# A change to a kernel

A Trainium2 kernel in raw Bass. Each change is traced through the code before it is run; then its result is given, and at the end why.

## The inputs

From the reference program:

~~~python
D_MODEL = 1024
BATCH = 1
SEQ = 512
DEPTH = 2
MEM_LEN = 256
NORM_EPS = 1e-6
RWKV_HEADS = 8
RWKV_HEAD_DIM = 64
RWKV_WIDTH = RWKV_HEADS * RWKV_HEAD_DIM
DECAY_LORA = 64
ICLR_LORA = 64
GATE_LORA = 128
RWKV_IN = 3 * RWKV_WIDTH + 2 * DECAY_LORA + 2 * ICLR_LORA + GATE_LORA
RWKV_SPLITS = [RWKV_WIDTH, 2 * RWKV_WIDTH, 3 * RWKV_WIDTH,
               3 * RWKV_WIDTH + 2 * DECAY_LORA,
               3 * RWKV_WIDTH + 2 * DECAY_LORA + 2 * ICLR_LORA]
SGU_WIDTH = D_MODEL // 2
SGU_GROUPS = 4
SGU_GROUP_DIM = SGU_WIDTH // SGU_GROUPS
SGU_CHUNK = 128
AB_IN = RWKV_IN + 2 * SGU_WIDTH
AB_OUT = RWKV_WIDTH + SGU_WIDTH
DIFF_HEADS = 8
DIFF_HEAD_DIM = 64
DIFF_V_DIM = 2 * DIFF_HEAD_DIM
DIFF_QK_WIDTH = DIFF_HEADS * 2 * DIFF_HEAD_DIM
DIFF_V_WIDTH = DIFF_HEADS * DIFF_V_DIM
DIFF_IN = 2 * DIFF_QK_WIDTH + DIFF_V_WIDTH
Q_BLOCK = 128
CROSS_HEADS = 4
CROSS_HEAD_DIM = D_MODEL // CROSS_HEADS
D_FF = 2816
CONV_WIDTH = 3
N_EVEN = (DEPTH + 1) // 2
N_ODD = DEPTH // 2
~~~

The reference program's inputs, by name, type and shape:

~~~text
x: float32 [1, 512, 1024]
mem: float32 [1, 256, 1024]
mem_norm: float32 [1024]
mix_norm: float32 [2, 1024]
cross_norm: float32 [2, 1024]
ffn_norm: float32 [2, 1024]
ab_w_in: float32 [1, 1024, 2944]
ab_shift_prev: float32 [1, 1920]
ab_shift_next: float32 [1, 1920]
rwkv_w0: float32 [1, 2, 512]
rwkv_w2: float32 [1, 2, 64, 512]
rwkv_a0: float32 [1, 2, 512]
rwkv_a2: float32 [1, 2, 64, 512]
rwkv_g2: float32 [1, 128, 512]
rwkv_k_k: float32 [1, 512]
rwkv_k_a: float32 [1, 512]
rwkv_r_k: float32 [1, 8, 64]
rwkv_out_gain: float32 [1, 8, 64]
sgu_v_gain: float32 [1, 512]
sgu_w_s: float32 [1, 4, 128, 128]
sgu_b: float32 [1, 4, 128]
ab_w_out: float32 [1, 1024, 1024]
diff_w_in: float32 [1, 1024, 3072]
diff_q_gain: float32 [1, 64]
diff_k_gain: float32 [1, 64]
diff_lambda_q1: float32 [1, 64]
diff_lambda_k1: float32 [1, 64]
diff_lambda_q2: float32 [1, 64]
diff_lambda_k2: float32 [1, 64]
diff_out_gain: float32 [1, 128]
diff_w_out: float32 [1, 1024, 1024]
cross_wq: float32 [2, 1024, 1024]
cross_wkv: float32 [2, 1024, 2048]
cross_q_gain: float32 [2, 256]
cross_k_gain: float32 [2, 256]
cross_wo: float32 [2, 1024, 1024]
ffn_w_up: float32 [2, 1024, 5632]
ffn_conv_w: float32 [2, 3, 5632]
ffn_conv_b: float32 [2, 5632]
ffn_w_down: float32 [2, 2816, 1024]
~~~

## The kernel

This version passes the check below. Parts that the changes do not touch are left out, as marked.

~~~python
import math
import concourse.bass as bass
from concourse import mybir
F32 = mybir.dt.float32
F32R = mybir.dt.float32r
ALU = mybir.AluOpType
ACT = mybir.ActivationFunctionType
AX = mybir.AxisListType
P = 128
D = 1024
DC = D // P
SEQ = 512
# ... lines 13 to 20 left out
CH = 64
NCH = SEQ // CH
# ... lines 23 to 46 left out
MASKS = ["LT", "UT", "UTI", "LTI", "T1f", "T1b", "U1f", "U1b"] + [f"X{d}{j}" for d in "fb" for j in range(2, 7)]
RK = {m: (i * CH, CH) for i, m in enumerate(MASKS)}
RK["bones"] = (len(MASKS) * CH, P)
RK["reset"] = (len(MASKS) * CH + P, SEQ)
RK["ident2"] = (len(MASKS) * CH + P + SEQ, HD)
RK_W = len(MASKS) * CH + P + SEQ + HD
# ... lines 53 to 55 left out
    def sig(self, instruction, by=1):
# ... lines 57 to 59 left out
def build(nc, a, out):
    sems = {}
    def S(name):
        if name not in sems:
            sems[name] = nc.alloc_semaphore(name)
        return sems[name]
# ... lines 66 to 78 left out
    X = sb("X", [P, NT, D], 0)
# ... lines 80 to 102 left out
    names5 = ["GBR", "GKA", "GKR", "AI", "UU"]
    U5 = {n: sb(n, [P, 2, 8, CH], r3 + 4096 * i) for i, n in enumerate(names5)}
    GBR, GKA, GKR, AI, UU = (U5[n] for n in names5)
    TT = sb("TT", [P, 2, 8, CH], r3 + 20480)
    XX = sb("XX", [P, 2, 8, CH], r3 + 24576)
# ... lines 108 to 161 left out
    PS = nc.alloc_psum_tensor("PS", [P, 8, BANK], F32)
# ... lines 163 to 168 left out
    plan, use = [], {}
# ... lines 170 to 173 left out
    def gemm(name, w, groups, k0, k1, nb, late=False):
        widths = [nb] * len(groups) if isinstance(nb, int) else nb
        slabs = list(range(k0, k1, 4))
        order = [(gi, k) for gi in range(len(groups)) for k in slabs]
        if late:
            order = [(gi, k) for k in reversed(slabs) for gi in range(len(groups))]
        g_list = [([], n, sum(widths[:gi])) for gi, n in enumerate(widths)]
        for gi, k in order:
# ... lines 182 to 246 left out
    def split_hi(A, upto):
        while A.split < min(upto, len(plan)):
# ... lines 249 to 252 left out
            A.e.activation(part(WHI[i % 3], i), part(WRAW[i % 2], i), ACT.Copy).then_inc(S("w_hi"), 1)
# ... lines 254 to 261 left out
    def gemm_pe(T, name, hi, lo, tokens_out=True, nt=SEQ, operand=None, beside=None):
        e = T.e
        for i, gi, si in sorted((i, gi, si) for gi, g in enumerate(gemms[name]) for si, (i, _, _) in enumerate(g[0])):
# ... lines 265 to 305 left out
    banks_before, before = {}, {0: None, 4: None}
# ... lines 307 to 321 left out
    def norm_act_back(A, tag, nt, gain, hi, b0=0):
        e = A.e
        for k in range(DC):
            e.wait_ge(*at(tag, "tp", k + 1))
            e.activation(hi(k)[:, 0:nt * P], PS[:, b0 + k % 4, 0:nt * P], ACT.Copy,
# ... lines 327 to 343 left out
    def square_tile_act(A, name, tag):
        def evac(gi, b, n):
            if gi == 1:
# ... lines 347 to 349 left out
                A.e.activation(SQ[:, :], X[:, b, :], ACT.Square, accum_out=SM[:, b:b + 1]).then_inc(sem(tag, "sq"), 1)
# ... lines 351 to 358 left out
    def scale_tile_dve(V, tag, t):
        V.e.wait_ge(*at(tag, "rstd", t + 1))
        V.e.tensor_scalar(XN[:, t, :], X[:, t, :], SM[:, 8 + t:9 + t], None, ALU.mult).then_inc(sem(tag, "xn"), 1)
# ... lines 362 to 385 left out
    def add_residual(V, name):
        def evac(gi, b, n):
            o = X[:, b, gi * 512:gi * 512 + 512]
            V.e.tensor_tensor(o, o, PS[:, bank_base(name, gi) + b, :], ALU.add).then_inc(sem(name, "ev"), 1)
        return evac
    def group_sums_dve(V, tok, sq, t, w, ready=None):
# ... lines 392 to 396 left out
        V.mine(e.tensor_reduce(SM[:, 32 + t * n:32 + t * n + n], sq[:, :].rearrange("p (g w) -> p g w", w=w),
                               AX.X, ALU.add))
# ... lines 399 to 420 left out
    def head_sums_act(A, name, dst, sums):
        def evac(gi, b, n):
# ... lines 423 to 427 left out
            A.e.activation(dst(gi, b), PS[:, b, :], ACT.Copy).then_inc(sem(name, "ev"), 1)
# ... lines 429 to 449 left out
    def turn_split_act(A):
        for k in range(DC):
            A.e.wait_ge(*at("dq", "ttp", k + 1))
            for c in range(2):
                r = slice(DHD * c, DHD * c + DHD)
                i = A.e.activation(QF[r, k, c, :], PS[r, 4 + k % 4, :], ACT.Copy,
                                   scale=COLS[r, COL["diff_q_gain"]:COL["diff_q_gain"] + 1])
            i.then_inc(sem("dq", "tev"), 1)
    def turn_act(A, tag, dst, nt, gain, b0=4):
        for k in range(DC):
            A.e.wait_ge(*at(tag, "ttp", k + 1))
            A.e.activation(dst(k), PS[:, b0 + k % 4, 0:nt * P], ACT.Copy, scale=gain(k))\
# ... lines 462 to 466 left out
    def zf_act(A):
        def evac(gi, b, n):
            c = gi * 4 + b
            A.e.activation(ZS[c][:, :], PS[:, b, :], ACT.Copy, scale=SM[:, 200 + c:201 + c]).then_inc(S("zf_main"), 1)
# ... lines 471 to 485 left out
    def zu_beside_act(A):
        def beside(s):
            if s == 0:
# ... lines 489 to 492 left out
                A.e.activation(WST[:, :, :], PS[:, 4, :].rearrange("p (g q) -> p g q", g=4), ACT.Copy).then_inc(S("wst"), 1)
# ... lines 494 to 539 left out
        prep_tanh_act(e, 0, 0, 6)
        prep_tanh_act(e, 0, 1, 4)
        prep_exp_act(e, 0)
    def rw0_dve(V):
        e = V.e
        e.wait_ge(S("w_lo"), fence)
        prep_sum_dve(V, 0)
        e.wait_ge(*at("zu", "done", 4))
        prep_scale_dve(V, 0)
    def zv_act(A):
        def evac(gi, b, n):
            A.e.activation(VG[:, b, :], PS[:, b, :], ACT.Gelu_apprx_tanh).then_inc(sem("zv", "ev"), 1)
            A.e.wait_ge(*at("zv", "ev", b + 1))
            if b > 0:
                A.e.wait_ge(S("sgu_sq"), b)
            A.e.activation(SQ1[:, :], VG[:, b, :], ACT.Square, accum_out=SM[:, b:b + 1]).then_inc(S("sgu_sq"), 1)
        return evac
    def zv_dve(V):
        e = V.e
        def scale(t):
            e.wait_ge(S("sgu_rstd"), t + 1)
            e.tensor_scalar(VG[:, t, :], VG[:, t, :], SM[:, 8 + t:9 + t], None, ALU.mult).then_inc(S("sgu_vg"), 1)
        def evac(gi, b, n):
            e.wait_ge(S("sgu_sq"), b + 1)
            e.tensor_scalar(SM[:, 4 + b:5 + b], SM[:, b:b + 1], 1.0 / 512, EPS, ALU.mult, ALU.add)\
                .then_inc(S("sgu_var"), 1)
            if b > 0:
                scale(b - 1)
            if b == NT - 1:
                scale(b)
        return evac
    def mix0_act(A):
        e = A.e
        for t in range(NT):
            e.wait_ge(S("rw0_vtp"), t + 1)
            e.activation(VTK[:, t, :], PS[:, 4 + t, :], ACT.Copy).then_inc(S("rw0_vtk"), 1)
        for g in range(SGU_G):
            e.wait_ge(S("sgu_b"), g + 1)
            e.activation(HHI[4 + g][:, :], BT[g % 2][:, :], ACT.Copy).then_inc(S("sgu_hi"), 1)
    def sgu_pool(G):
        for t in range(NT):
            G.e.wait_ge(S("sgu_var"), t + 1)
            G.e.tensor_tensor(SM[:, 8 + t:9 + t], SM[:, 4 + t:5 + t], SM[:, 16:17], ALU.pow).then_inc(S("sgu_rstd"), 1)
    def mix0_dve(V):
        e = V.e
        def low_part(g):
            e.wait_ge(S("sgu_hi"), g + 1)
            e.tensor_tensor(HLO[4 + g][:, :], BT[g % 2][:, :], HHI[4 + g][:, :].bitcast(F32), ALU.subtract)\
                .then_inc(S("sgu_lo"), 1)
        for g in range(SGU_G):
            e.wait_ge(S("sgu_mm"), g + 1)
            if g >= 2:
                e.wait_ge(S("sgu_lo"), g - 1)
            b = BT[g % 2]
            V.mine(e.scalar_tensor_tensor(b[:, :].rearrange("p (n q) -> p n q", n=NT),
                                          PS[:, 4 + g, :].rearrange("p (n q) -> p n q", n=NT), col("sgu_v_gain", g),
                                          SGUB[:, g, :].unsqueeze(1).to_broadcast([P, NT, P]), ALU.mult, ALU.add))
            V.wait_mine()
            e.tensor_tensor(b[:, :], b[:, :], UG[:, g, :], ALU.mult).then_inc(S("sgu_b"), 1)
            if g >= 1:
                low_part(g - 1)
        low_part(SGU_G - 1)
    def mix0_pe(T):
        e = T.e
        e.wait_ge(S("wst"), 1)
        e.wait_ge(S("p_lorafree"), 2)
        for t in range(NT):
            for j in range(NJ):
                mm = e.transpose(PS[:, 4 + t, j * P:j * P + P], ZS[ZV + j][:, t * P:t * P + P], ident)
            mm.then_inc(S("rw0_vtp"), 1)
        e.wait_ge(S("sgu_vg"), NT)
        for g in range(SGU_G):
            e.wait_ge(S("rw0_vtk"), g + 1)
            for n in range(NT):
                mm = e.matmul(PS[:, 4 + g, n * P:n * P + P], VG[:, n, g * P:g * P + P], WST[:, g, :], start=True, stop=True)
            mm.then_inc(S("sgu_mm"), 1)
    LV = 5
    STEPS = NCH - 1
    M_LT, M_UT = ("LT", "UT"), ("UT", "LT")
    M_INC = ("UTI", "LTI")
# ... lines 620 to 625 stand in the diff
        return PS[:, b:b + 2, c0:c0 + n]
    def units(tile):
        return tile.rearrange("p (b t) k -> p b t k", b=2)
    def mask8(name):
        return rk(name).unsqueeze(1).to_broadcast([P, 8, CH])
    def mask24(name):
        return rk(name).unsqueeze(1).unsqueeze(1).to_broadcast([P, 2, NT, CH])
    def lora_pe(e, j, which, b0):
        for d in range(2):
            mm = e.matmul(PS[:, b0 + d, :], WL2[half(d), which, j * P:j * P + P], ZS[ZW + which][half(d), :],
                          start=True, stop=True)
        mm.then_inc(S("p_lora"), 1)
    def gram_pe(T, j):
        e = T.e
        ar = AR[j % 2]
        e.wait_ge(S("p_fm"), j + 1)
        if j > 0:
            e.wait_ge(S("p_rfree"), j)
        for d in range(2):
            for t in range(NT):
                for hh in range(2):
                    for x in range(2):
                        mm = e.matmul(PS[xs(x), 4 + hh, (d * NT + t) * CH:(d * NT + t) * CH + CH],
                                      ar[half(hh), d, 0, chunk(t, x)], BET[half(hh), d, chunk(t, x)], start=True, stop=True)
        mm.then_inc(S("p_a"), 1)
        for l, d, b in ((BET, 0, 6), (BET, 1, 0), (KAP, 0, 4), (KAP, 1, 6)):
            if l is KAP:
                e.wait_ge(S("p_afree" if d == 0 else "p_bfree"), 2 * j + (2 if d == 0 else 1))
            elif j > 0:
                e.wait_ge(S("p_yfree" if d == 0 else "p_pfree"), j)
            for t in range(NT):
                for hh in range(2):
                    for x in range(2):
                        mm = e.matmul(PS[xs(x), b + hh, t * P:t * P + P].rearrange("p (s k) -> p s k", s=2),
                                      l[half(hh), d, chunk(t, x)], ar[half(hh), d, 0:2, chunk(t, x)], start=True, stop=True)
            mm.then_inc(S("p_g"), 1)
    def chain_pe(e, j, i):
        if i == 1:
            e.wait_ge(S("p_pt"), j + 1)
            e.wait_ge(S("p_qfree"), j + 1)
            e.wait_ge(S("p_rt"), j + 1)
            e.wait_ge(S("p_yfree"), j + 1)
        else:
            e.wait_ge(S("c_state"), j * (STEPS - 1) + i - 1)
        o = ((i, i - 1), (NCH - 1 - i, NCH - i))
        if i < STEPS:
            for d in range(2):
                for hh in range(2):
                    mm = e.matmul(PS[half(hh), 4, d * HD:d * HD + HD], PT[half(hh), d, o[d][0], :],
                                  QT[half(hh), d, o[d][1], :], start=True, stop=True)
            mm.then_inc(S("c_mm"), 1)
        if i > 1:
            e.wait_ge(S("c_yfree"), j * STEPS + i - 1)
        for d in range(2):
            slot = d if i < NCH // 2 else 1 - d
            for hh in range(2):
                mm = e.matmul(PS[half(hh), 5, slot * CH:slot * CH + CH], QT[half(hh), d, o[d][1], :],
                              RT[half(hh), d, o[d][0] * CH:o[d][0] * CH + CH], start=True, stop=True)
        mm.then_inc(S("c_y"), 1)
    def chain_dve(e, j, i):
        if i < STEPS:
            e.wait_ge(S("c_mm"), j * (STEPS - 1) + i)
            s = QT[:, :, :, :].rearrange("p d c v -> p (d c) v")[:, i:16 - i:15 - 2 * i, :]
            e.tensor_tensor(s, s, PS[:, 4, 0:2 * HD].rearrange("p (d v) -> p d v", d=2), ALU.add).then_inc(S("c_state"), 1)
        e.wait_ge(S("c_y"), j * STEPS + i)
        lo, hi = min(i, NCH - 1 - i), max(i, NCH - 1 - i)
        y = YL[:, j, :].rearrange("p (c t) -> p c t", t=CH)[:, lo:hi + 1:hi - lo, :]
        e.tensor_tensor(y, y, PS[:, 5, 0:2 * CH].rearrange("p (d t) -> p d t", d=2), ALU.add).then_inc(S("c_yfree"), 1)
    def side_pe(T, j, s):
        e = T.e
        if s == 1:
            e.wait_ge(S("p_gfree"), 2 * (j + 1))
            for d in range(2):
                mm = e.matmul(PS[:, 6, :], rk("bones"), TMP[0][:, d, :], start=(d == 0), stop=(d == 1))
            mm.then_inc(S("p_bonmm"), 1)
        elif s == 2:
            if j + 1 < NJ:
                e.wait_ge(S("p_bonfree"), j + 1)
                lora_pe(e, j + 1, 0, 6)
        elif s == 3:
            if j + 1 < NJ:
                e.wait_ge(S("p_lorafree"), 2 * j + 3)
                lora_pe(e, j + 1, 1, 6)
        elif s == 4:
            if j + 1 < NJ:
                e.wait_ge(S("p_lorafree"), 2 * j + 4)
            else:
                e.wait_ge(S("p_bonfree"), j + 1)
            for d in range(2):
                for t in range(NT):
                    for hh in range(2):
                        mm = e.transpose(PS[:, 6 + hh, (d * NT + t) * HD:(d * NT + t) * HD + HD],
                                         AR[j % 2][half(hh), d, 0, t * P:t * P + P], KC[half(hh), HD * hh:HD * hh + HD])
            mm.then_inc(S("p_tok"), 1)
        elif s in (5, 6):
            e.wait_ge(S("p_tokfree"), 3 * j + s - 4)
            for d in range(2):
                for t in range(NT):
                    mm = e.transpose(PS[:, 6 + d, t * P:t * P + P], (BET, KAP)[s - 5][:, d, t * P:t * P + P], ident)
            mm.then_inc(S("p_tok"), 1)
        elif s == 8:
            e.wait_ge(S("p_tokfree"), 3 * j + 3)
            for d in range(2):
                for u in range(8):
                    hh, t = divmod(u, NT)
                    for x in range(2):
# ... lines 732 to 737 stand in the diff
        for lv in range(LV):
            for d in range(2):
                e.wait_ge(S(f"p_u{d}"), j * (LV + 1) + lv + 1)
                if lv == 0 and d == 0:
# ... lines 742 to 751 stand in the diff
                chain_pe(e, j - 1, 2 * lv)
            for d in range(2):
                e.wait_ge(S("p_xm"), 2 * (j * LV + lv) + d + 1)
                if lv == 0:
# ... lines 756 to 772 stand in the diff
                    e.wait_ge(S("p_gfree"), 2 * j + 1)
                chain_pe(e, j - 1, 2 * lv + 1)
        for d in range(2):
            e.wait_ge(S(f"p_u{d}"), (j + 1) * (LV + 1))
# ... lines 777 to 783 stand in the diff
            for t in range(NT):
                for x in range(2):
                    for hh in range(2):
                        mm = e.matmul(PS[half(hh), b + x, col0 + t * CH:col0 + t * CH + CH], l(d, hh, t, x), r(d, hh, t, x),
                                      start=first == "each" or first == "bank" and t == 0,
                                      stop=last == "each" or last == "bank" and t == NT - 1)
            return mm
        v = lambda d, hh, t, x: VTK[xs(x), t, j * P + HD * hh:j * P + HD * hh + HD]
        w = lambda d, hh, t, x: WU[d][xs(x), hh * NT + t, 0:HD]
        uu = lambda d, hh, t, x: WU[d][xs(x), hh * NT + t, HD:P]
        gbr = lambda d, hh, t, x: GBR[xs(x), d, hh * NT + t, :]
        gkr = lambda d, hh, t, x: GKR[xs(x), d, hh * NT + t, :]
        bp = lambda d, hh, t, x: BPD[xs(x), d, t, HD * hh:HD * hh + HD]
        kp = lambda d, hh, t, x: KPD[xs(x), d, t, HD * hh:HD * hh + HD]
        tail(6, 0, 0, v, gkr, "bank", "")
        tail(6, 0, 1, v, gkr, "", "")
        if j > 0:
            e.wait_ge(S("c_yfree"), j * STEPS)
        for d in range(2):
            e.wait_ge(S("p_wuc"), 2 * j + d + 1)
            mm = tail(4, d * 256, d, w, gbr, "each", "each")
        mm.then_inc(S("p_r"), 1)
        tail(6, 0, 0, uu, gbr, "", "")
        tail(6, 0, 1, uu, gbr, "", "bank").then_inc(S("p_y"), 1)
        tail(0, 0, 0, w, bp, "each", "each")
        tail(0, 256, 1, w, bp, "each", "each").then_inc(S("p_p"), 1)
        for d in range(2):
            for t in range(NT):
                for l, r, first in ((bp, uu, True), (kp, v, False)):
                    for x in range(2):
                        for hh in range(2):
                            mm = e.matmul(PS[half(hh), 2 + x, d * 256 + t * CH:d * 256 + t * CH + CH], l(d, hh, t, x),
                                          r(d, hh, t, x), start=first, stop=not first)
        mm.then_inc(S("p_q"), 1)
    def chain_end_pe(T):
        for i in range(1, NCH):
            chain_pe(T.e, NJ - 1, i)
        T.e.wait_ge(S("c_yfree"), NJ * STEPS)
    def prep_tanh_act(e, j, which, b0):
        if which == 0:
            if j > 0:
                e.wait_ge(S("p_bonmm"), j)
        e.wait_ge(S("p_lora"), 2 * j + which + 1)
        if which == 1 and j > 0:
            e.wait_ge(S("p_fm"), j)
        for d in range(2):
            n = d * NJ + j
            i = e.activation(TMP[which][:, d, :], PS[:, b0 + d, :], ACT.Tanh, scale=0.5,
                             bias=SM[:, 216 + 8 * which + n:217 + 8 * which + n])
        i.then_inc(S("p_lorafree"), 1)
    def prep_exp_act(e, j):
        e.wait_ge(S("p_c"), j + 1)
        e.activation(TMP[3][:, :, :], TMP[3][:, :, :], ACT.Exp).then_inc(S("p_e"), 1)
        e.activation(TMP[0][:, :, :], TMP[2][:, :, :], ACT.Exp).then_inc(S("p_e"), 1)
        e.wait_ge(S("p_e"), 3 * j + 2)
        e.activation(TMP[2][:, :, :], TMP[2][:, :, :], ACT.Exp, scale=-1.0).then_inc(S("p_e"), 1)
    def side_act(A, j, s):
        e = A.e
        if s == 1:
            e.wait_ge(S("p_bonmm"), j + 1)
            e.activation(BON[j][:, :], PS[:, 6, :], ACT.Copy).then_inc(S("p_bonfree"), 1)
        elif s in (2, 3):
            if j + 1 < NJ:
                prep_tanh_act(e, j + 1, s - 2, 6)
        elif s == 4:
            e.wait_ge(S("p_tok"), 3 * j + 1)
            for d in range(2):
                i = e.activation(units(AXT[:, d, :, 0:HD]),
                                 banks2(6, d * 256, 256).rearrange("p b (t k) -> p b t k", k=HD), ACT.Copy)
            i.then_inc(S("p_tokfree"), 1)
        elif s in (5, 6):
            e.wait_ge(S("p_tok"), 3 * j + s - 3)
            for d in range(2):
                i = e.activation((BPD, KPD)[s - 5][:, d, :, :], PS[:, 6 + d, :].rearrange("p (t k) -> p t k", k=P), ACT.Copy)
            i.then_inc(S("p_tokfree"), 1)
        elif s == 7:
            if j + 1 < NJ:
                prep_exp_act(e, j + 1)
        elif s == 8:
            for d in range(2):
                e.wait_ge(S("p_x0"), 2 * j + d + 1)
                e.activation(AXT[:, d, :, HD:P], PS[:, 6 + d, :].rearrange("p (u k) -> p u k", k=HD), ACT.Copy)\
                    .then_inc(S("p_ax"), 1)
    def pair_act(A, j):
        e = A.e
        for lv in range(LV):
# ... lines 870 to 880 stand in the diff
            e.wait_ge(S("p_wu"), 2 * j + d + 1)
            e.activation(WU[d][:, :, :], PS[:, 2 * d:2 * d + 2, :].rearrange("p b (u k) -> p (b u) k", k=P), ACT.Copy)\
                .then_inc(S("p_wuc"), 1)
        e.wait_ge(S("p_y"), j + 1)
        e.activation(YL[:, j, :].rearrange("p (t x i) -> p t x i", t=NT, x=2),
                     banks2(6, 0, 256).rearrange("p x (t i) -> p t x i", i=CH), ACT.Copy).then_inc(S("p_yfree"), 1)
        e.wait_ge(S("p_q"), j + 1)
        if j > 0:
            e.wait_ge(S("c_y"), j * STEPS)
        for d in range(2):
            i = e.activation(QT[:, d, :, :].rearrange("p (t x) v -> p t x v", x=2),
                             banks2(2, d * 256, 256).rearrange("p x (t v) -> p t x v", v=HD), ACT.Copy)
        i.then_inc(S("p_qfree"), 1)
    def ecl(d, j):
        o = (128 if d == 0 else 64) + j * NCH
        return SM[:, o:o + NCH]
    def prep_sum_dve(V, j):
        e = V.e
        e.wait_ge(S("p_lorafree"), 2 * j + 1)
        V.mine(e.tensor_scalar(TMP[0][:, :, :], TMP[0][:, :, :], -0.5 * DECAY, -0.5 * DECAY, ALU.mult, ALU.add))
        e.wait_ge(S("p_lorafree"), 2 * j + 2)
        V.mine(e.tensor_scalar(TMP[1][:, :, :], TMP[1][:, :, :], 0.5, 0.5, ALU.mult, ALU.add))
        V.wait_mine()
        V.mine(e.tensor_tensor_scan(TMP[2][:, 0, :], rk("reset"), TMP[0][:, 0, :], 0.0, ALU.mult, ALU.add))
        V.mine(e.tensor_tensor_scan(TMP[2][:, 1, ::-1], rk("reset"), TMP[0][:, 1, ::-1], 0.0, ALU.mult, ALU.add))
        V.wait_mine()
        e.tensor_tensor(TMP[3][:, :, :], TMP[2][:, :, :], TMP[0][:, :, :], ALU.subtract).then_inc(S("p_c"), 1)
    def both(ap):
        return ap.unsqueeze(1).to_broadcast([P, 2, SEQ])
    def prep_scale_dve(V, j):
        e = V.e
        r, k, kk, ar = both(ZS[ZR + j][:, :]), both(ZS[ZK + j][:, :]), both(KK[:, j, :]), AR[j % 2]
        e.wait_ge(S("p_e"), 3 * j + 1)
        e.scalar_tensor_tensor(ar[:, :, 0, :], kk, -1.0, TMP[3][:, :, :], ALU.mult, ALU.mult)
        e.wait_ge(S("p_e"), 3 * j + 2)
        V.mine(e.tensor_tensor(ar[:, :, 1, :], r, TMP[0][:, :, :], ALU.mult))
        for d, last in ((0, CH - 1), (1, 0)):
            V.mine(e.tensor_copy(ecl(d, j), TMP[0][:, d, last::CH]))
        e.wait_ge(S("p_e"), 3 * j + 3)
        V.wait_mine()
        V.mine(e.tensor_scalar(TMP[3][:, :, :], TMP[1][:, :, :], col("rwkv_k_a", j), SM[:, 232 + j:233 + j], ALU.mult, ALU.add))
        if j > 0:
            e.wait_ge(S("p_tok"), 3 * j)
        V.mine(e.tensor_tensor(BET[:, :, :], kk, TMP[1][:, :, :], ALU.mult))
        V.wait_mine()
        V.mine(e.tensor_tensor(TMP[3][:, :, :], TMP[3][:, :, :], k, ALU.mult))
        V.wait_mine()
        e.scalar_tensor_tensor(TMP[0][:, :, :], TMP[3][:, :, :], col("rwkv_r_k", j), r, ALU.mult, ALU.mult)
        e.tensor_tensor(BET[:, :, :], BET[:, :, :], TMP[2][:, :, :], ALU.mult)
        e.tensor_tensor(KAP[:, :, :], TMP[3][:, :, :], TMP[2][:, :, :], ALU.mult).then_inc(S("p_fm"), 1)
    def part2(b, s):
        return PS[:, b:b + 2, :].rearrange("p b (t s k) -> p b t s k", s=2, k=CH)[:, :, :, s, :]
    def gram_dve(V, j):
        e = V.e
        e.wait_ge(S("p_a"), j + 1)
        for d in range(2):
            e.tensor_tensor(units(AI[:, d, :, :]), banks2(4, d * 256, 256).rearrange("p b (t k) -> p b t k", k=CH),
                            mask24(M_LT[d]), ALU.mult).then_inc(S("p_afree"), 1)
        for d, b in ((0, 6), (1, 0)):
            e.wait_ge(S("p_g"), 4 * j + d + 1)
            V.mine(e.tensor_tensor(units(UU[:, d, :, :]), part2(b, 0), mask24(M_U1[d]), ALU.mult))
            e.tensor_tensor(units(GBR[:, d, :, :]), part2(b, 1), mask24(M_INC[d]), ALU.mult).then_inc(S("p_bfree"), 1)
        e.wait_ge(S("p_afree"), 2 * j + 2)
        for d in range(2):
            V.mine(e.tensor_tensor(AI[:, d, :, :], AI[:, d, :, :], mask8("ident2"), ALU.add))
            V.wait_mine()
            e.tensor_tensor(UU[:, d, :, :], UU[:, d, :, :], mask8("ident2"), ALU.add).then_inc(S(f"p_u{d}"), 1)
        for d in range(2):
            e.tensor_tensor(TT[:, d, :, :], AI[:, d, :, :], mask8(M_T1[d]), ALU.mult).then_inc(S("p_tt"), 1)
    def gram_k_dve(V, j):
        e = V.e
        for d, b in ((0, 4), (1, 6)):
            e.wait_ge(S("p_g"), 4 * j + d + 3)
            e.tensor_tensor(units(GKA[:, d, :, :]), part2(b, 0), mask24(M_UT[d]), ALU.mult)
            e.tensor_tensor(units(GKR[:, d, :, :]), part2(b, 1), mask24(M_INC[d]), ALU.mult).then_inc(S("p_gfree"), 1)
    def tail_dve(V, j):
        e = V.e
        e.wait_ge(S("p_r"), j + 1)
        for d in range(2):
            i = e.tensor_tensor(RT[:, d, :].rearrange("p (t x i) -> p t x i", t=NT, x=2),
                                banks2(4, d * 256, 256).rearrange("p x (t i) -> p t x i", i=CH),
                                AR[j % 2][:, d, 1, :].rearrange("p (t x i) -> p t x i", t=NT, x=2), ALU.add)
        i.then_inc(S("p_rfree"), 1)
        e.wait_ge(S("p_p"), j + 1)
        for d in range(2):
            i = e.tensor_tensor(PT[:, d, :, :].rearrange("p (t x) v -> p t x v", x=2),
                                banks2(0, d * 256, 256).rearrange("p x (t v) -> p t x v", v=HD),
                                rk("ident2").unsqueeze(1).unsqueeze(1).to_broadcast([P, NT, 2, HD]), ALU.add)
        i.then_inc(S("p_pfree"), 1)
    def decay_dve(V, j):
        e = V.e
        e.wait_ge(S("p_rfree"), j + 1)
        e.wait_ge(S("p_pfree"), j + 1)
        for d, (lo, hi, back) in enumerate(((1, NCH, -1), (0, NCH - 1, 1))):
            prev = ecl(d, j)[:, lo + back:hi + back].unsqueeze(2).to_broadcast([P, NCH - 1, HD])
            p = PT[:, d, lo:hi, :]
            i = e.tensor_tensor(p, p, prev, ALU.mult)
            if d == 1:
                i.then_inc(S("p_pt"), 1)
            r = RT[:, d, lo * CH:hi * CH].rearrange("p (c t) -> p c t", t=CH)
            i = e.tensor_tensor(r, r, prev, ALU.mult)
            if d == 1:
                i.then_inc(S("p_rt"), 1)
    def pair_dve(V, j):
        e = V.e
        gram_dve(V, j)
# ... lines 987 to 994 stand in the diff
                    decay_dve(V, j - 1)
            for s in (2 * lv, 2 * lv + 1):
                if j > 0 and 1 <= s <= STEPS:
                    chain_dve(e, j - 1, s)
            if lv == 2 and j + 1 < NJ:
                prep_sum_dve(V, j + 1)
            if lv == 3 and j + 1 < NJ:
                prep_scale_dve(V, j + 1)
        tail_dve(V, j)
    def chain_end_dve(V):
        e = V.e
        e.wait_ge(S("p_yfree"), NJ)
        decay_dve(V, NJ - 1)
        for i in range(1, NCH):
            chain_dve(e, NJ - 1, i)
    def fin_pe(T):
        e = T.e
        for j in range(NJ):
            e.wait_ge(S("f_sq"), j + 1)
            e.matmul(PS[:, j, :], rk("bones"), YQ[j][:, :], start=True, stop=True).then_inc(S("f_mm"), 1)
            e.matmul(PS[:, 4 + j, :], WL2[:, 2, j * P:j * P + P], ZS[ZG][:, :], start=True, stop=True)\
                .then_inc(S("f_mm"), 1)
        e.wait_ge(S("f_norm"), NJ)
        e.wait_ge(S("f_gate"), NJ)
    def fin_act(A):
        e = A.e
        for j in range(NJ):
            e.activation(YQ[j][:, :], YL[:, j, :], ACT.Square).then_inc(S("f_sq"), 1)
        for j in range(NJ):
            e.wait_ge(S("f_mm"), 2 * j + 1)
            e.activation(YQ[4 + j][:, :], PS[:, j, :], ACT.Sqrt, scale=1.0 / HD, bias=SM[:, 25:26])\
                .then_inc(S("f_norm"), 1)
            e.wait_ge(S("f_mm"), 2 * j + 2)
            e.activation(YQ[j][:, :], PS[:, 4 + j, :], ACT.Copy).then_inc(S("f_gate"), 1)
        split_hi(A, fence + 2)
        for j in range(NJ):
            e.wait_ge(S("f_out"), j + 1)
            e.activation(HHI[j][:, :], YQ[4 + j][:, :], ACT.Copy).then_inc(S("f_hi"), 1)
    def fin_dve(V):
        e = V.e
        for j in range(NJ):
            V.mine(e.tensor_tensor(BON[j][:, :], BON[j][:, :], ZS[ZV + j][:, :], ALU.mult))
        for j in range(NJ):
            y = YQ[4 + j]
            e.wait_ge(S("f_norm"), j + 1)
            V.mine(e.reciprocal(y[:, :], y[:, :]))
            V.wait_mine()
            V.mine(e.tensor_tensor(y[:, :], y[:, :], YL[:, j, :], ALU.mult))
            V.wait_mine()
            V.mine(e.scalar_tensor_tensor(y[:, :], y[:, :], col("rwkv_out_gain", j), BON[j][:, :], ALU.mult, ALU.add))
            V.wait_mine()
            e.wait_ge(S("f_gate"), j + 1)
            e.tensor_tensor(y[:, :], y[:, :], YQ[j][:, :], ALU.mult).then_inc(S("f_out"), 1)
            if j == 0:
                split_lo(V, fence + 2)
        for j in range(NJ):
            e.wait_ge(S("f_hi"), j + 1)
            e.tensor_tensor(HLO[j][:, :], YQ[4 + j][:, :], HHI[j][:, :].bitcast(F32), ALU.subtract)\
                .then_inc(S("f_lo"), 1)
    SC = 1.0 / math.sqrt(XD)
    def xattn_pe(T, l):
        e, xa = T.e, f"xa{l}"
        for t in range(NT + 2):
            if t < NT:
                if t >= 2:
                    e.wait_ge(*at(xa, "xe", XH * (t - 1)))
                for h in range(XH):
                    for k in range(2):
                        mm = e.matmul(PS[:, 4 * (t % 2) + h // 2, (h % 2) * MEM:(h % 2) * MEM + MEM],
                                      QFT[:, 2 * h + k, t * P:t * P + P], KFT[:, 2 * h + k, :],
                                      start=(k == 0), stop=(k == 1))
                mm.then_inc(sem(xa, "xl"), 1)
            if 1 <= t <= NT:
                xturn_pe(e, xa, t - 1)
            if t >= 2:
                xout_pe(e, xa, t - 2)
    def xturn_pe(e, xa, t):
        e.wait_ge(*at(xa, "xn", t + 1))
        if t >= 1:
            e.wait_ge(*at(xa, "xpc", 2 * t))
# ... lines 1075 to 1091 left out
    def xattn_act(A, l):
        e, xa = A.e, f"xa{l}"
        for t in range(NT + 2):
# ... lines 1095 to 1100 left out
            if 1 <= t <= NT:
                for hp in range(2):
                    e.wait_ge(*at(xa, "xtp", 2 * (t - 1) + hp + 1))
                    e.activation(PTR[:, 2 * hp:2 * hp + 2, :, (t - 1) * P:t * P],
                                 PS[:, 2 + hp, :].rearrange("p (h k q) -> p h k q", h=2, k=2), ACT.Copy)\
                        .then_inc(sem(xa, "xpc"), 1)
            if t >= 2:
                for q in range(2):
                    e.wait_ge(*at(xa, "xpv", 2 * (t - 2) + q + 1))
                    e.activation(HIS[:, 4 * q:4 * q + 4, (t - 2) * P:(t - 1) * P], xout(q), ACT.Copy)\
                        .then_inc(sem(xa, "xohi"), 1)
    def xattn_dve(V, l):
        e, xa = V.e, f"xa{l}"
        for t in range(NT + 2):
            b = 4 * (t % 2)
            if t < NT:
# ... lines 1117 to 1119 left out
                for q in range(2):
                    V.mine(e.tensor_reduce(SM[:, 32 + b + 2 * q:34 + b + 2 * q],
                                           PS[:, b + q, :].rearrange("p (h k) -> p h k", h=2), AX.X, ALU.max))
# ... lines 1123 to 1139 left out
    def up_act(A, l, h):
        name = f"up{l}{h}"
        def evac(gi, b, n):
# ... lines 1143 to 1152 left out
            else:
                A.e.wait_ge(*at(name, "g", 2 * gi + b - 1))
                A.e.activation(GHI[2 * gi + b - 2][:, :], SG[b - 2][:, :], ACT.Copy).then_inc(sem(name, "hi"), 1)
# ... lines 1156 to 1213 left out
    def dattn_act(A):
        e = A.e
        def copy(m):
# ... lines 1217 to 1219 left out
            e.activation(ATT[m % 2][:, :, :], PS[:, 4 + m % 2, :].rearrange("p (k q) -> p k q", k=NT), ACT.Copy)\
                .then_inc(S("datc"), 1)
        def out(m):
            h, t = divmod(m, NT)
            e.wait_ge(S("dpv"), m + 1)
            e.activation(OTK[:, t, h * P:h * P + P], PS[:, 6 + m % 2, 0:P], ACT.Copy, scale=sx(m, 6))\
                .then_inc(S("dov"), 1)
        def bias(h):
# ... lines 1228 to 1230 left out
            e.activation(BIAS[h % 2][:, :], DIST[:, :], ACT.Copy, scale=-slope / DSC).then_inc(S("dbias"), 1)
# ... lines 1232 to 1305 left out
    def dout_act(A):
        e = A.e
        for k in range(DC):
            e.wait_ge(*at("do", "ttp", k + 1))
            e.activation(HHI[k][:, :], PS[:, 4 + k % 4, :], ACT.Copy, scale=SM[:, 27:28]).then_inc(sem("do", "hi"), 1)
# ... lines 1311 to 1316 left out
    def load_x(e):
        for t in range(NT):
            e.dma_start(X[:, t, :], a["x"][0, t * P:t * P + P, :]).then_inc(S(f"x_in{t}"), 16)
    def load_vectors(e):
# ... lines 1321 to 1323 left out
        for i, tile in enumerate(VEC_TILES):
            row = 0
            for name, rows in tile:
# ... lines 1327 to 1331 left out
                else:
                    if name == "ffn_conv_w":
                        v = src.rearrange("l t (r p) -> (l t r) p", p=P)[(i - 2) * 88:(i - 1) * 88, :]
                    elif name in ("rwkv_r_k", "rwkv_out_gain"):
                        v = src.rearrange("e (r h) n -> (e r) (h n)", h=2)
                    elif name in ("rwkv_w0", "rwkv_a0"):
                        v = src.rearrange("e d (r p) -> (e d r) p", p=P)
                    elif name == "mem_norm":
# ... lines 1340 to 1390 left out
    def lambda_dve(V):
# ... lines 1392 to 1396 left out
        for i in range(2):
            e.tensor_reduce(SM[:, 28 + i:29 + i], LAM[:, P * i:P * i + HD], AX.X, ALU.add).then_inc(S("lam_dot"), 1)
# ... lines 1399 to 1432 left out
    def copy_out(A, name, dst):
        def evac(gi, b, n):
            A.e.activation(dst(gi, b), PS[:, b, :], ACT.Copy).then_inc(sem(name, "ev"), 1)
# ... lines 1436 to 1487 left out
    def scalar_program(A):
        def side(name, evac=None, limit=None, beside=None):
            gemm_side(A, name, split_hi, evac, limit, beside)
        norm_act_front(A, "n0", X, SQ, NT, arrives=True)
# ... lines 1492 to 1495 left out
        side("zf", zf_act(A), fence)
        lambda_act(A)
        side("zu", zu_act(A), fence, zu_beside_act(A))
        rw0_act(A)
        side("zv", zv_act(A), fence)
# ... lines 1501 to 1508 left out
        for l in range(2):
            if l == 1:
                norm_act_back(A, "n1", NT, gcol("mix_norm", 1), hhi, 4)
                side("dk", copy_out(A, "dk", to_tok(TOKK)))
                side("dq", copy_out(A, "dq", to_tok(TOKQ)))
                turn_act(A, "dk", lambda k: KF[:, k, :], NT, lambda k: col("diff_k_gain"))
                side("dv", copy_out(A, "dv", to_tok(VV)))
# ... lines 1516 to 1524 left out
            side(("ab", "do")[l], beside=mem_front)
            norm_act_back(A, f"m{l}", MT, gcol("mem_norm"), mhi, 4 * l)
            A.meet()
            norm_act_front(A, f"nx{l}", X, SQ, NT)
            side(f"kk{l}", head_sums_act(A, f"kk{l}", to_tok(KTOK), 64))
            norm_act_back(A, f"nx{l}", NT, gcol("cross_norm", l), hhi, 4)
            side(f"xq{l}", head_sums_act(A, f"xq{l}", to_tok(QTOK), 32))
            turn_act(A, f"xk{l}", lambda k: KFT[:, k, :], MT, lambda k: col("cross_k_gain", 2 * l + k % 2))
            side(f"kv{l}", copy_out(A, f"kv{l}", to_tok(VMEM)))
# ... lines 1534 to 1536 left out
            side(f"xo{l}", square_tile_act(A, f"xo{l}", f"nf{l}"))
            norm_act_back(A, f"nf{l}", NT, gcol("ffn_norm", l), hhi, 4)
            for h in range(2):
                side(f"up{l}{h}", up_act(A, l, h))
                side(f"dn{l}{h}", square_tile_act(A, "dn01", "n1") if (l, h) == (0, 1) else None)
    def vector_program(V):
        def side(name, evac=None, limit=None, beside=None):
            gemm_side(V, name, split_lo, evac, limit, beside)
        norm_dve_front(V, "n0", X, XN, NT)
# ... lines 1546 to 1550 left out
        side("zf", zf_dve(V), fence)
        lambda_dve(V)
        side("zu", None, fence, zu_beside_dve(V))
        rw0_dve(V)
        side("zv", zv_dve(V), fence)
# ... lines 1556 to 1563 left out
        for l in range(2):
            if l == 1:
# ... lines 1566 to 1568 left out
                side("dk")
                side("dq", beside=group_norm_beside(V, "dk", TOKK, "dk"))
                side("dv", beside=group_norm_beside(V, "dq", TOKQ, "dq"))
# ... lines 1572 to 1581 left out
            side(("ab", "do")[l], add_residual(V, ("ab", "do")[l]), beside=mem_front)
            norm_dve_back(V, f"m{l}", MT, gcol("mem_norm"), mhi, mlo, 4 * l)
            V.meet()
            norm_dve_front(V, f"nx{l}", X, XN, NT)
            side(f"kk{l}")
            norm_dve_back(V, f"nx{l}", NT, gcol("cross_norm", l), hhi, hlo, 4)
            head_norm_dve(V, f"xk{l}", f"kk{l}", KTOK, MT, 32)
            side(f"xq{l}")
            head_norm_dve(V, f"xqn{l}", f"xq{l}", QTOK, NT, 0)
            side(f"kv{l}")
            V.meet()
            xattn_dve(V, l)
            side(f"xo{l}", residual_and_norm_dve(V, f"xo{l}", f"nf{l}"))
            norm_dve_back(V, f"nf{l}", NT, gcol("ffn_norm", l), hhi, hlo, 4)
            for h in range(2):
                side(f"up{l}{h}", up_dve(V, l, h))
                side(f"dn{l}{h}", residual_and_norm_dve(V, "dn01", "n1") if (l, h) == (0, 1)
# ... lines 1599 to 1632 left out
    with block:
# ... lines 1634 to 1649 left out
        def _(e):
# ... lines 1651 to 1661 left out
            for g in range(2):
                for t in range(NT):
                    e.wait_ge(*at("dn11", "ev", NT * g + t + 1))
                    e.dma_start(out[0, t * P:t * P + P, g * 512:g * 512 + 512], X[:, t, g * 512:g * 512 + 512])\
                        .then_inc(S("stored"), 16)
            e.wait_ge(S("stored"), 16 * 2 * NT)
def host_constants():
    import numpy as np
    i = np.arange(P)
    p, f = i[:, None] % CH, i[None, :CH]
# ... lines 1672 to 1674 left out
    for lv in range(2, 7):
        level = same(1 << lv) & ~same(1 << (lv - 1))
        c[f"Xf{lv}"] = (level & (p < f)) | (p == f)
        c[f"Xb{lv}"] = (level & (p > f)) | (p == f)
    p, f = i[:, None], i[None, :]
    c["bones"] = same(HD)
    c["reset"] = np.broadcast_to((np.arange(SEQ) % CH != 0)[None, :], (P, SEQ))
# ... lines 1682 to 1704 left out
~~~

## The check

Each version is built for the chip and then run in the instruction-level simulator with its race detector on. The run must end, and the outputs must be finite and agree with the reference within bounds. A version can fail by a data race, a semaphore race, a deadlock, NaN or inf, wrong values, a read of memory that it has not written, or a refusal by the build. The simulator fills memory that was never written with NaN and refuses most reads of bytes that still belong to an earlier tile. The race detector takes semaphore waits and drains, with what follows from them, as order. Queue order serves between TensorE's matmuls and transposes, except in the row-tile case below; on another engine it does not order a compute instruction's write after an earlier compute instruction's read, whatever the distance. It also counts as data races, when nothing orders them, two engines on one PSUM bank and 32-partition quadrant, reads included; two matmuls from different row tiles of one tiling mode into one bank and quadrant; and two Pool instructions in which different Q7 cores both read or both write the same 16 partitions, the cores being counted from each operand's start partition. A wait on an engine's compute instruction covers its earlier compute instructions. Most reads of SBUF or PSUM bytes last written under another tensor's name are refused, padding included.

## Change 1, to the kernel above

~~~diff
--- before.py
+++ after.py
@@ -620,6 +620,35 @@
     M_T1, M_U1 = ("T1f", "T1b"), ("U1f", "U1b")
     def xs(x):
         return slice(CH * x, CH * x + CH)
+    SIDES = ((0, 0, 0, 0, 0), (0, 1, 1, 1, 1), (0, 0, 1, 0, 1), (0, 1, 0, 1, 0))
+    def side(lv, u):
+        return SIDES[u % 4][lv]
+    def order_x(lv):
+        return sorted(range(8), key=lambda u: side(lv, u))
+    def order_t(lv):
+        return sorted(range(8), key=lambda u: side(lv, u) ^ side(lv + 1, u))
+    def mixed(order):
+        return [(p, order[p]) for i in range(4) for p in (i, 4 + i)]
+    def place_u(lv, u):
+        return order_x(lv).index(u) if lv >= 0 else u
+    def place_t(lv, u):
+        return order_t(lv).index(u) if lv >= 0 else u
+    def to_x(lv, d, p, h):
+        if lv == 0:
+            return PS[xs(h), 2 * d, p * CH:p * CH + CH]
+        return PS[xs(h), 2 * d + p // 4, p % 4 * CH:p % 4 * CH + CH]
+    def to_t(lv, d, p, h):
+        if lv == 0:
+            return PS[xs(h), 2 * d + 1, p * CH:p * CH + CH]
+        return PS[xs(h), 2 * d + p // 4, 256 + p % 4 * CH:256 + p % 4 * CH + CH]
+    def from_x(lv, d):
+        if lv == 0:
+            return PS[:, 2 * d, :].rearrange("p (b t k) -> p b t k", b=2, k=CH)
+        return banks2(2 * d, 0, 256).rearrange("p b (t k) -> p b t k", k=CH)
+    def from_t(lv, d):
+        if lv == 0:
+            return PS[:, 2 * d + 1, :].rearrange("p (b t k) -> p b t k", b=2, k=CH)
+        return banks2(2 * d, 256, 256).rearrange("p b (t k) -> p b t k", k=CH)
     def chunk(t, x):
         return slice(t * P + x * CH, t * P + x * CH + CH)
     def banks2(b, c0, n):
@@ -732,6 +761,13 @@
                         mm = e.matmul(PS[xs(x), 6 + d, u * CH:u * CH + CH], GKA[xs(x), d, u, :],
                                       VTK[xs(x), t, j * P + HD * hh:j * P + HD * hh + HD], start=True, stop=True)
                 mm.then_inc(S("p_x0"), 1)
+    def t_product(e, lv, d, places):
+        for i in range(0, len(places), 2):
+            for y in range(2):
+                for p, u in places[i:i + 2]:
+                    mm = e.matmul(to_t(lv, d, p, y ^ side(lv, u) ^ side(lv + 1, u)), XX[xs(y), d, order_x(lv).index(u), :],
+                                  TT[xs(y), d, place_t(lv - 1, u), :], start=True, stop=True)
+        return mm
     def pair_pe(T, j):
         e = T.e
         gram_pe(T, j)
@@ -742,10 +778,13 @@
                     e.wait_ge(S("p_bfree"), 2 * j + 2)
                 if lv == 0 and d == 1 and j > 0:
                     e.wait_ge(S("p_qfree"), j)
-                for u in range(8):
+                if lv == 1:
+                    e.wait_ge(S(f"p_t{d}"), j * (LV - 1) + 1)
+                for i in range(0, 8, 2):
                     for x in range(2):
-                        mm = e.matmul(PS[xs(x), 2 * d, u * CH:u * CH + CH], AI[xs(x), d, u, :], UU[xs(x), d, u, :],
-                                      start=True, stop=True)
+                        for p, u in mixed(order_x(lv))[i:i + 2]:
+                            mm = e.matmul(to_x(lv, d, p, x ^ side(lv, u)), AI[xs(x), d, u, :],
+                                          UU[xs(x), d, place_u(lv - 1, u), :], start=True, stop=True)
                 mm.then_inc(S("p_x"), 1)
             side_pe(T, j, 2 * lv)
             if j > 0 and 1 <= 2 * lv <= STEPS:
@@ -756,17 +795,20 @@
                     e.wait_ge(S("p_tt"), 2 * j + d + 1)
                 else:
                     e.wait_ge(S(f"p_t{d}"), j * (LV - 1) + lv)
-                for u in range(8):
-                    for x in range(2):
-                        mm = e.matmul(PS[xs(x), 2 * d, u * CH:u * CH + CH], TT[xs(x), d, u, :], XX[xs(x), d, u, :],
-                                      start=True, stop=True)
+                for i in range(0, 8, 2):
+                    for y in range(2):
+                        for p, u in mixed(order_x(lv))[i:i + 2]:
+                            mm = e.matmul(to_x(lv, d, p, y ^ side(lv, u)), TT[xs(y), d, place_t(lv - 1, u), :],
+                                          XX[xs(y), d, p, :], start=True, stop=True)
                 mm.then_inc(S(f"p_un{d}"), 1)
-                if lv < LV - 1:
-                    for u in range(8):
-                        for x in range(2):
-                            mm = e.matmul(PS[xs(x), 2 * d + 1, u * CH:u * CH + CH], XX[xs(x), d, u, :], TT[xs(x), d, u, :],
-                                          start=True, stop=True)
-                    mm.then_inc(S(f"p_tn{d}"), 1)
+                if lv == 0:
+                    t_product(e, lv, d, [(p, order_t(lv)[p]) for p in range(4)]).then_inc(S(f"p_ts{d}"), 1)
+                elif lv < LV - 1:
+                    t_product(e, lv, d, mixed(order_t(lv))).then_inc(S(f"p_tn{d}"), 1)
+            if lv == 0:
+                for d in range(2):
+                    e.wait_ge(S(f"p_ts{d}"), j + 1)
+                    t_product(e, lv, d, [(p, order_t(lv)[p]) for p in range(4, 8)]).then_inc(S(f"p_tn{d}"), 1)
             side_pe(T, j, 2 * lv + 1)
             if j > 0 and 2 * lv + 1 <= STEPS:
                 if lv == 0:
@@ -777,7 +819,8 @@
             e.wait_ge(S("p_ax"), 2 * j + d + 1)
             for u in range(8):
                 for x in range(2):
-                    mm = e.matmul(PS[xs(x), 2 * d + u // 4, (u % 4) * P:(u % 4) * P + P], UU[xs(x), d, u, :],
+                    mm = e.matmul(PS[xs(x), 2 * d + u // 4, (u % 4) * P:(u % 4) * P + P],
+                                  UU[xs(x), d, place_u(LV - 1, u), :],
                                   AXT[xs(x), d, u, :], start=True, stop=True)
             mm.then_inc(S("p_wu"), 1)
         def tail(b, col0, d, l, r, first, last):
@@ -870,11 +913,11 @@
             side_act(A, j, 2 * lv)
             for d in range(2):
                 e.wait_ge(S(f"p_un{d}"), j * LV + lv + 1)
-                e.activation(UU[:, d, :, :], PS[:, 2 * d, :].rearrange("p (u k) -> p u k", k=CH), ACT.Copy)\
+                e.activation(units(UU[:, d, :, :]), from_x(lv, d), ACT.Copy)\
                     .then_inc(S(f"p_u{d}"), 1)
                 if lv < LV - 1:
                     e.wait_ge(S(f"p_tn{d}"), j * (LV - 1) + lv + 1)
-                    e.activation(TT[:, d, :, :], PS[:, 2 * d + 1, :].rearrange("p (u k) -> p u k", k=CH), ACT.Copy)\
+                    e.activation(units(TT[:, d, :, :]), from_t(lv, d), ACT.Copy)\
                         .then_inc(S(f"p_t{d}"), 1)
             side_act(A, j, 2 * lv + 1)
         for d in range(2):
@@ -987,8 +1030,8 @@
         for lv in range(LV):
             for d in range(2):
                 e.wait_ge(S("p_x"), 2 * (j * LV + lv) + d + 1)
-                e.tensor_tensor(XX[:, d, :, :], PS[:, 2 * d, :].rearrange("p (u k) -> p u k", k=CH),
-                                mask8(f"X{'fb'[d]}{lv + 2}"), ALU.mult).then_inc(S("p_xm"), 1)
+                e.tensor_tensor(units(XX[:, d, :, :]), from_x(lv, d),
+                                mask24(f"X{'fb'[d]}{lv + 2}"), ALU.mult).then_inc(S("p_xm"), 1)
             if lv == 0:
                 gram_k_dve(V, j)
                 if j > 0:
~~~

### Trace

1. Hunks in order.
   - New helpers: `SIDES`, `side`, `order_x`, `order_t`, `mixed`, `place_u`, `place_t`. `to_x`/`from_x` and `to_t`/`from_t` place the X and T products.
   - At lv 0, X is in bank 2d and T is in bank 2d+1. At lv >= 1, both are split over banks 2d and 2d+1, X in columns 0 to 255 and T in columns 256 to 511.
   - `t_product`: TensorE, reads XX and TT, writes `to_t`.
   - `pair_pe`: a new wait on `p_t{d}` at lv 1 only, the X product through `to_x`, the U product through `to_x`. T at lv 0 is in two parts with a new semaphore `p_ts{d}`. The W/U product reads UU at `place_u(LV - 1, u)`.
   - `pair_act`: the copies to UU and TT read `from_x` and `from_t`.
   - `pair_dve`: the masked XX reads `from_x` and uses `mask24`.

2. Index values of the helpers. Sides by u%4: lv 0 is 0,0,0,0; lv 1 is 0,1,0,1; lv 2 is 0,1,1,0; lv 3 is 0,1,0,1; lv 4 is 0,1,1,0. So `order_x(0)` is 0..7, `order_x(1)` is 0,2,4,6,1,3,5,7 and `order_x(2)` is 0,3,4,7,1,2,5,6. Each level from 1 up has four units of each side, so places 0 to 3 (bank 2d) hold side 0 and places 4 to 7 (bank 2d+1) hold side 1. For T the key is side(lv)^side(lv+1): lv 0 gives 0,1,0,1, lv 1 gives 0,0,1,1, lv 2 gives 0,0,1,1, lv 3 gives 0,0,1,1. Again four and four. Each row of `SIDES` has 5 entries, and `t_product` reaches lv+1 = 4 at most, so no index runs out.

3. Do the values stay with the right chunk? X reads AI and UU at half x and writes half x^side(lv), so XX half y holds chunk y^side(lv). The U product needs TT of that same chunk in half y. The T product of lv-1 reads half y' = x^side(lv-1) and writes y'^side(lv-1)^side(lv) = x^side(lv), which is the needed half. U then goes to y^side(lv) = x, so UU returns to its natural half. At lv 0, TT and UU come from `gram_dve` in unit order, and `place_t(-1, u)` and `place_u(-1, u)` return u. The tail reads `place_u(4, u)` against AXT at u. The arithmetic agrees.

4. Do two row tiles meet in one bank and quadrant? For lv >= 1, in bank 2d row tile y writes half y, and in bank 2d+1 it writes half 1-y. X, U and T all follow that mapping, so different row tiles write different quadrants. At lv 0, T uses one bank, 2d+1, for both mappings. Places 0 to 3 have key 0 and end in `.then_inc(S(f"p_ts{d}"), 1)`. Places 4 to 7 follow `e.wait_ge(S(f"p_ts{d}"), j + 1)`. For j = 0 the wait is for 1, for j = 3 it is for 4, and there is one increment per pair and direction. A wait on the engine's completion increment orders the row tiles. The W/U product puts row tile x into half x of bank 2d+1, after `p_u{d}` at (j+1)*6, which follows the last U product. Closed as well.

5. Can the new waits deadlock? X at lv 1, d = 0 waits for `p_t0` >= 4j+1. ScalarE raises it after `p_un0` and `p_tn0` of lv 0, both issued by TensorE earlier, since both second halves of T come before `side_pe(T, j, 1)`. ScalarE's `side_act(A, j, 1)` stands after its copies. No cycle.

6. Shapes: `from_x` gives [P, 2, 4, 64] at both kinds of level, `units(...)` gives the same, and `mask24` broadcasts [P, 2, NT, CH] with NT = 4. The DVE operation has one PSUM input and one SBUF input, with fp32 addresses. Legal.

7. Who shares banks at lv 1, j = 0, d = 0? TensorE issues the U product into banks 0 and 1, columns 0 to 255, and its last matmul raises `p_un0`. With no wait in between, it goes on to `t_product(e, lv, d, mixed(order_t(lv))).then_inc(S(f"p_tn{d}"), 1)`. That writes `PS[xs(h), 2 * d + p // 4, 256 + ...]`, also banks 0 and 1, in all four quadrants. ScalarE meanwhile runs `e.wait_ge(S(f"p_un{d}"), j * LV + lv + 1)`, here for 2, and then `e.activation(units(UU[:, d, :, :]), from_x(lv, d), ACT.Copy)`, which reads banks 0 and 1. Its wait on `p_tn0` stands only after this copy.

8. Does anything order that copy against the T matmuls? TensorE's wait on `p_t0` before the U product concerns lv 0's copy, and nothing on TensorE waits on `p_u0` until X of lv 2. ScalarE's condition is met as soon as the U product ends, exactly while T streams. Before the change T had bank 2d+1 and U bank 2d, so the two engines were apart. Disjoint columns do not help. The Trainium skill's PSUM page says a TensorE write and a ScalarE read on one bank and 32-partition quadrant collide whatever the columns. This is an unordered pair on the first pair's lv 1, and again at lv 2 and 3.

9. The next place: X of lv 2 waits only on `p_u{d}` >= 6j+3. ScalarE raises that before the copy of `from_t(1, d)` into TT, which reads banks 2d and 2d+1. The condition `if lv == 1:` gives no `p_t` wait here. `side_pe(T, j, 3)` waits on `p_lorafree`, raised earlier on ScalarE, and `chain_pe` waits on DVE's semaphores. So X of lv 2 for d = 0 may also write banks 0 and 1 while that copy reads them. The same happens at lv 3 and 4.

10. DVE's read of `from_x` for XX at lv >= 1: the U product waits on `p_xm`, which covers it. The T product follows the U product, so it too is after that read. At lv 0, T of bank 2d+1 and U of bank 2d stay apart, and ScalarE's T copy has its `p_tn` wait.

11. Weighing. The placement algebra, the row tiles, the semaphore counts and the shapes all hold. The first fault met is at j = 0, lv 1: TensorE's T product against ScalarE's UU copy in banks 2d and 2d+1, with no semaphore between them on any schedule. The missing `p_t` wait at lv 2 and above comes second. The data are in disjoint columns, so the values might well be right, but the race detector should report a PSUM bank conflict. The forecast is a data race.

Verdict before the run: it fails with a data race (chance of passing: 4 in 100).

### Result

The version failed with a data race.

~~~text
PsumBankConflict: PSUM bank conflict (core 0): Activation READ(PS) and the earlier PE WRITE(PS) both use PSUM bank 0, partitions 0-31, and nothing orders them: the earlier instruction is PE instruction #890 and engine Activation is only synchronized with PE instructions through #877.
Prior Instruction I-1190 :  PE Matmult out=[dt.float32@PS_set+448:[[4096, 64], [1, 64]]] in=[dt.float32@TT_95_set+384:[[1024, 64], [1, 64]], dt.float32@XX_96_set+384:[[1024, 64], [1, 64]]] start_tensor_calc=True stop_tensor_calc=True tile_size=(64, 64) tile_position=(0, 0) 
Current Instruction I-11874 : ACT Activation wait:S[p_un0]>=2 out=[dt.float32@UU_94_set:[[1024, 128], [1, 512]]] in=[dt.float32@PS_set:[[4096, 128], [512, 2], [1, 256]], 0, 1, 0] func=ActivationFunctionType.Copy  update:S[p_u0]++1
~~~

## Trying a fix

Steps 7 and 8 found this. The prior PE #890 is the level 1 T matmul at `PS` column 448, place 3 in bank 0; the reader is `UU`'s copy at `p_un0`>=2, ordered only through #877. Step 9's missing `p_t` wait is mended too.

~~~diff
--- before.py
+++ after.py
@@ -779,6 +779,6 @@
                 if lv == 0 and d == 1 and j > 0:
                     e.wait_ge(S("p_qfree"), j)
-                if lv == 1:
-                    e.wait_ge(S(f"p_t{d}"), j * (LV - 1) + 1)
+                if lv >= 1:
+                    e.wait_ge(S(f"p_t{d}"), j * (LV - 1) + lv)
                 for i in range(0, 8, 2):
                     for x in range(2):
@@ -805,4 +805,5 @@
                     t_product(e, lv, d, [(p, order_t(lv)[p]) for p in range(4)]).then_inc(S(f"p_ts{d}"), 1)
                 elif lv < LV - 1:
+                    e.wait_ge(S(f"p_u{d}"), j * (LV + 1) + lv + 2)
                     t_product(e, lv, d, mixed(order_t(lv))).then_inc(S(f"p_tn{d}"), 1)
             if lv == 0:
~~~

DVE raises `p_u{d}` once per pair and each level's copy once, so `lv + 2` covers this level's U copy. X then waits for the previous level's T copy, numbered `j * (LV - 1) + lv`. ScalarE needs only products already issued and side work already fed, so no cycle appears. The remaining risk is a fault in the half swaps or row tiles that the first conflict hid; the recount finds none. Chance of passing: 88 in 100.

The patched version passed the check.

The run confirms the two waits together, and with them the row tiles and half swaps that the first stop had left unchecked; the patched version was not run on a chip. The patch cures the fault and keeps the new placement. It gives up the overlap of each U copy at levels 1 to 3 with its own direction's T product. The wider `p_t` wait was not tested alone; it repeats the U product's later `p_t` wait.

## Why change 1 failed

The rule that decides the case is the check's: two engines on one PSUM bank and 32-partition quadrant need an order, reads included and whatever the columns. The skill's PSUM page states the same.

Before the change U and T had a bank each, so U's copy could run beside the T matmuls with no wait.

A chip would be harmed if the accesses overlap: by the PSUM page they raise `PSUM_COLLISION`, and colliding reads mostly return wrong data.

The trace in hindsight. The forecast was right, and by the real cause. Steps 7 and 8 decided it.

The index tables of step 2, the wait values in steps 4, 5 and 9 and the half mapping of step 3 recount correctly.

Step 11 is false for a chip where it says "the values might well be right": colliding reads mostly return wrong data, whatever the columns.

The second fault, step 9's X of lv 2 against the `from_t` copy, was never run by itself. The patched version closes it by the `p_t` wait at each level from 1 up. The first run stopped before it could settle the row-tile closure of step 4; the pass of the patched version, which leaves those lines as they were, bears it out within each product. Between a T product and the U product before it or the X product after it, the new waits also give an order, so the pass does not test the row tiles there by the mapping alone. No deciding step rested on left-out lines.

To carry over. When a change packs two products into different columns of the same PSUM banks, check for each one's evacuation whether TensorE may already be writing the other there. A semaphore raised by the first product does not cover the second.
